# A change to a kernel

A Trainium2 kernel in Tile. Each change is traced through the code before it is run; then its result is given, and at the end why.

## The inputs

From the reference program:

~~~python
D_MODEL = 1024
BATCH = 1
SEQ = 512
DEPTH = 1
CHUNK = 64
N_MEM = 256
A_HEADS = 8
A_HEAD_DIM = 64
A_WIDTH = A_HEADS * A_HEAD_DIM
DECAY_LORA = 64
AAA_LORA = 64
GATE_LORA = 128
LNX_EPS = 64e-5
B_BLOCKS = 8
B_WIDTH = 512
B_BLOCK_DIM = B_WIDTH // B_BLOCKS
B_CONV = 4
LRU_C = 8.0
X_HEADS = 4
X_HEAD_DIM = D_MODEL // X_HEADS
D_FF = 2816
FFN_CONV = 3
NORM_EPS = 1e-6
RWKV_COLS = 3 * A_WIDTH + DECAY_LORA + AAA_LORA + GATE_LORA
P_IN = RWKV_COLS + 2 * B_WIDTH + 2 * D_MODEL
kernel_name = "hybrid_rwkv7_rglru_gated_block"
~~~

The reference program's inputs, by name, type and shape:

~~~text
x: float32 [1, 512, 1024]
mem: float32 [1, 256, 1024]
norm_mix_g: float32 [1, 1024]
w_in: float32 [1, 1024, 4864]
b_in: float32 [1, 4864]
mu_shift: float32 [1, 1792]
w0: float32 [1, 512]
w_lora_up: float32 [1, 64, 512]
a0: float32 [1, 512]
a_lora_up: float32 [1, 64, 512]
g_lora_up: float32 [1, 128, 512]
k_k: float32 [1, 512]
k_a: float32 [1, 512]
r_k: float32 [1, 8, 64]
lnx_g: float32 [1, 512]
lnx_b: float32 [1, 512]
w_branch_a: float32 [1, 512, 1024]
conv_b_w: float32 [1, 4, 512]
conv_b_b: float32 [1, 512]
w_rg_a: float32 [1, 8, 64, 64]
b_rg_a: float32 [1, 512]
w_rg_x: float32 [1, 8, 64, 64]
b_rg_x: float32 [1, 512]
lru_lambda: float32 [1, 512]
w_branch_b: float32 [1, 512, 1024]
w_mix_out: float32 [1, 1024, 1024]
norm_x_g: float32 [1, 1024]
norm_mem_g: float32 [1, 1024]
w_cq: float32 [1, 1024, 1024]
w_ckv: float32 [1, 1024, 2048]
w_co: float32 [1, 1024, 1024]
norm_ffn_g: float32 [1, 1024]
w_ffn_in: float32 [1, 1024, 5632]
ffn_conv_w: float32 [1, 3, 2816]
ffn_conv_b: float32 [1, 2816]
w_ffn_out: float32 [1, 2816, 1024]
norm_final_g: float32 [1024]
~~~

## The kernel

This version passes the check below. Parts that the changes do not touch are left out, as marked.

~~~python
import math
from contextlib import ExitStack, nullcontext
from itertools import chain, islice
import concourse.bass as bass
import concourse.tile as tile
from concourse import mybir
from concourse._compat import with_exitstack
F32 = mybir.dt.float32
F32R = mybir.dt.float32r
AF = mybir.ActivationFunctionType
ALU = mybir.AluOpType
AX = mybir.AxisListType
PSUM = bass.MemoryType.PSUM
DRAM = bass.MemoryType.DRAM
P = 128
T = 512
D = 1024
KB = D // P
NMEM = 256
NH = 8
HD = 64
NC = T // HD
NPAIR = NH // 2
FB = 2816 // P
# ... lines 25 to 47 stand in the diff
q_ps2_0:10 o_ps2 q_ps2_0 q_ps2_1:18 o_ps3 q_ps2_1 q_ps3_0:16 sc_ps2_0 sc_ps2_1 q_ps3_0:14 sc_ps2_2 prT_ps2:2
sc_ps2_3 prT_ps2:2 q_ps3_0:16 prT_ps2 q_ps3_0 q_ps3_1:16 o_ps4 q_ps3_1:16 o_ps5 q_ps3_1 co_ps0:16 sc_ps3_0
sc_ps3_1 co_ps0:14 sc_ps3_2 prT_ps3:2 sc_ps3_3 prT_ps3:2 co_ps0:6 co_ps4:10 prT_ps3 co_ps4:10 o_ps6 co_ps4:12
o_ps7 co_ps4:4 co_ps0:6 co_ps4:6 co_ps0 co_ps4 co_ps1
""".split()
PV_LAYOUT = [
    ("b_in", 38), ("mu", 14), ("w0", 4), ("a0", 4), ("k_k", 4), ("k_a", 4), ("r_k", 4),
    ("lnx_g", 4), ("lnx_b", 4), ("cbw", 16), ("cbb", 4), ("b_ga", 4), ("b_gx", 4), ("lam", 4),
# ... lines 56 to 65 left out
def hybrid_block_kernel(ctx: ExitStack, tc: tile.TileContext, xT_d, mT_d, pv_d, cst_d, win_d, wk_d, wv_d,
                        lup_d, gup_d, rga_d, rgx_d, wba_d, wbb_d, wmix_d, wq_d, wo_d, wfi_d, wfo_d, out_d):
    nc = tc.nc
    V, S = nc.vector, nc.scalar
    class Products:
        def __init__(self):
            self.made = {}
        def log(self, out, ins):
            self.made.setdefault(out.tensor.source_name, []).append(ins.ins)
            return ins
        def matmul(self, out, *args, **kw):
            return self.log(out, nc.tensor.matmul(out, *args, **kw))
        def transpose(self, out, *args):
            return self.log(out, nc.tensor.transpose(out, *args))
        def arrange(self, order):
            last = None
            for item in order:
                name, _, n = item.partition(":")
                tiles = [t for t in self.made if t == name or t.startswith(name + "_")]
                left = sorted((i for t in tiles for i in self.made[t]), key=lambda i: int(i.name.split("-")[1]))
# ... lines 86 to 88 left out
                for i in take:
                    if last is not None:
                        tc.add_manual_dep(i, last.name, mybir.DependencyInfo(
                            mybir.DependencyClass.NoSync, mybir.DependencyReason.DATA), reason="order of products")
                    last = i
    PE = Products()
    wp = ctx.enter_context(tc.tile_pool(name="wp", bufs=3))
# ... lines 96 to 110 left out
    ident = cst[:, 0:P]
    bones = cst[:, P:2 * P]
    smask = cst[:, 2 * P:2 * P + T]
    scmask = cst[:, 2 * P + T:]
    def par(name, i, n=1):
        o = PV[name][0]
        return pv[:, o + i:o + i + n]
    def parall(name):
# ... lines 119 to 124 stand in the diff
        return hi[:, at:at + 1024], wp.tile([P, 1024], F32R, tag="wl", name=f"{name}_l{g}")
    def stream(dram, name, between=None, order=None, at=0):
        for g in order or range(dram.shape[0]):
            with tc.high_priority():
                raw = wp.tile([P, 1024], F32, tag="wr", name=f"{name}_r{g}", bufs=4)
                n = 512 if len(wdma) < 2 else 1024
                ins = nc.sync.dma_start(raw, dram[g])
                if between is not None:
                    tc.keep_in_program_order(ins)
                    between(0)
                elif len(wdma) == 1:
                    tc.add_manual_dep(ins.ins, mdma[-1].ins.name, mybir.DependencyInfo(
                        mybir.DependencyClass.NoSync, mybir.DependencyReason.DATA), reason="order of the loads")
                wdma.append(ins)
# ... lines 139 to 145 stand in the diff
            yield hi, lo
    nraw = [0]
    def raw_tile(shape, name):
        nraw[0] += 1
        if nraw[0] > 5 and nraw[0] % 5 == 0:
            return pc.tile(shape, F32, tag="wr", name=name, bufs=1)
        return wp.tile(shape, F32, tag="wr", name=name, bufs=4)
    def stream_quarters(srcs, name):
        for g, src in enumerate(srcs):
            with tc.high_priority():
                raw = raw_tile([P, 2, T], f"{name}_r{g}")
                wdma.append(nc.sync.dma_start(raw, src))
                hi, lo = (t.rearrange("p (n f) -> p n f", n=2) for t in weight_tiles(name, g, OFF))
                S.copy(hi, raw)
                V.tensor_tensor(lo, raw, hi.bitcast(F32), ALU.subtract)
            for i in range(2):
                yield hi[:, i], lo[:, i]
    class Units:
        def __init__(self, dram, name, order=None, at=0):
            self.dram, self.name, self.it, self.left = dram, name, None, 0
            self.order, self.at = order, at
        def fill(self, between=None):
            if self.it is None:
                self.it = stream(self.dram, self.name, between, self.order, self.at)
            self.hi, self.lo = next(self.it)
            self.left, self.i = 8, 0
        def next(self):
# ... lines 173 to 177 left out
            return self.hi[:, i * P:(i + 1) * P], self.lo[:, i * P:(i + 1) * P]
    def sum_exact(ps, blocks, src, pool, tag, name):
        hi = pool.tile(list(src.shape), F32R, tag=tag, name=f"{name}_h", bufs=2)
        lo = pool.tile(list(src.shape), F32R, tag=tag, name=f"{name}_l", bufs=2)
        S.copy(hi, src)
        V.tensor_tensor(lo, src, hi.bitcast(F32), ALU.subtract)
        PE.matmul(ps, blocks, hi, start=True, stop=False)
        PE.matmul(ps, blocks, lo, start=False, stop=True)
    def mm3(ps, lh, ll, rh, rl, start, stop, **kw):
        first = PE.matmul(ps, lh, rh, start=start, stop=False, **kw)
        PE.matmul(ps, lh, rl, start=False, stop=False, **kw)
        PE.matmul(ps, ll, rh, start=False, stop=stop, **kw)
        return first
    sums = iter(())
    def sum_behind(ins, n=1):
        for put in islice(sums, n):
            tc.add_manual_dep(tc.keep_in_program_order(put()).ins, ins.ins.name, mybir.DependencyInfo(
                mybir.DependencyClass.Sync, mybir.DependencyReason.DATA), reason="pace of the sums")
    def dense_lo_last(ps, units, rhs, nkb):
        w = [units.next() for _ in range(nkb)]
        for kb in range(nkb):
            for i in range(2):
                PE.matmul(ps, w[kb][0], rhs(kb)[i], start=kb == i == 0, stop=False)
        for kb in range(nkb):
            PE.matmul(ps, w[kb][1], rhs(kb)[0], start=False, stop=kb == nkb - 1)
    def dense(ps, units, rhs, nkb, nsum=0):
        n = min(ps.shape[-1], T // 2)
        for kb in range(nkb):
            wh, wl = units.next()
            rh, rl = rhs(kb)
            for o in range(0, ps.shape[-1], n):
                ins = mm3(ps[:, o:o + n], wh, wl, rh[:, o:o + n], rl[:, o:o + n],
                          kb == 0 and o == 0, kb == nkb - 1, skip_group_check=o > 0)
            if kb * nsum % nkb < nsum:
                sum_behind(ins)
        return ins
# ... lines 214 to 229 left out
    def rsqrt(out, src, scale, bias, load=True):
        if load:
            ins = ln_exp_set()
            with tc.issue_after(ins.ins):
# ... lines 234 to 238 left out
    class Tables:
# ... lines 240 to 244 left out
        def queue(self, f):
            if self.last is None:
                self.last = tc.keep_in_program_order(f())
            else:
                with tc.issue_after(self.last.ins):
# ... lines 250 to 264 left out
    def rstd_bc(out, ssq, n, pool=None, scratch=None, load=True, split=None, **kw):
        ps = rw_ps("rs_ps", pool, **kw)
        if split is None:
            PE.matmul(ps[:, :n], ones, ssq, start=True, stop=True)
        else:
            sum_exact(ps[:, :n], onesr, ssq, *split)
# ... lines 271 to 276 left out
    with tc.tile_pool(name="p0", bufs=1, reuse_waits="tile") as p0:
        wake = rw_ps("wake")
        with tc.high_priority():
            for i in range(NWAKE):
                PE.matmul(wake, onesr, onesr.unsqueeze(1).to_broadcast([P, 4, P]), start=True, stop=True)
# ... lines 282 to 285 left out
        mraw = p0.tile([P, KB, NMEM], F32, name="mraw")
# ... lines 287 to 293 left out
        def split_m(k):
            g = gm[:, k:k + 1]
            hi = S.activation(m2[:, 0, k, :], mraw[:, k, :], AF.Identity, scale=g)
# ... lines 297 to 329 left out
        def k_out(m):
            kt = p0.tile([P, NMEM], F32, tag="kt", name=f"kt{m}", bufs=8)
            ins = V.tensor_tensor(kt, k_ps[m], rm, ALU.mult)
# ... lines 333 to 367 left out
        for hf in range(2):
            pss = [(mm_ps if hf else rw_ps)(f"v_ps{hf}_{i}") for i in range(2)]
            for k2 in range(4):
                wh, wl = next(st)
                for kk in range(2):
                    kb = 2 * k2 + kk
                    rh, rl = wh[:, kk * T:(kk + 1) * T], wl[:, kk * T:(kk + 1) * T]
                    for i in range(2):
                        sl = slice(i * P, (i + 1) * P)
                        mm3(pss[i], m2[:, 0, kb, sl], m2[:, 1, kb, sl], rh, rl, kb == 0, kb == KB - 1)
            if hf == 0:
                x_norm()
            for i in range(2):
                vt = p0.tile([P, T], F32, tag="vt", name=f"vt{hf}_{i}", bufs=2)
                S.activation(vt, pss[i], AF.Copy, scale=rmc[:, i:i + 1])
                nc.scalar.dma_start(dV[i, :, hf * T:(hf + 1) * T], vt)
        with tc.issue_after(wdma[-1].ins):
            nc.sync.dma_start(cst, cst_d)
        with tc.issue_after(last_k.ins):
# ... lines 387 to 437 left out
    SLOT = {"s1": 0, "s2": 1, "s4": 2, "s3": 3}
    dS = [dr.tile([NQ, P, 4, T], F32, name=f"dS{b}") for b in range(FB // NQ)]
    def w_sums():
# ... lines 441 to 450 left out
        for b in range(nb + 1):
            for k in range(4):
                if b < nb:
                    yield (put(b, "s1", (2, 1), False), put(b, "s1", (2, 2)),
                           put(b, "s3", (2, 1), False), put(b, "s3", (1, 1)))[k]
                if b and k < 2:
                    yield (put(b - 1, "s4", "s2", False), put(b - 1, "s4", (1, 2)))[k]
                elif b < nb and k > 1:
                    yield (put(b, "s2", "s1", False), put(b, "s2", (1, 1)))[k - 2]
    HB = FB // 2
# ... lines 461 to 470 left out
    dO = {(n, m): dr.tile([P, HB * P], F32, name=f"dO{n}_{m}") for n in ("s1", "s2", "s3") for m in range(MQ)}
    def out_sums(names):
# ... lines 473 to 476 left out
        for n in names:
            for m in range(MQ):
                if n == "s1":
                    yield from runs(n, m, 2, 1)
                    yield from runs(n, m, 2, 2, **add)
                elif n == "s2":
                    yield lambda m=m: nc.gpsimd.dma_start(dO["s2", m], dO["s1", m])
                    yield from runs(n, m, 1, 1, **add)
                elif n == "s3":
                    yield from runs(n, m, 2, 1)
                    yield from runs(n, m, 1, 1, **add)
                else:
                    yield from runs("s2", m, 1, 2, **add)
    pa_ctx = ExitStack()
    pa = pa_ctx.enter_context(tc.tile_pool(name="pa", bufs=1, reuse_waits="tile"))
    BZ = pa.tile([P, NPAIR * NC, P], F32, tag="AR", name="BZ")
    KBt = big.tile([P, NPAIR, 2 * NC, HD], F32, tag="x16", name="KBt")
    vT = pa.tile([P, NPAIR, T], F32, name="vT")
# ... lines 495 to 497 left out
    tp = tp_ctx.enter_context(tc.tile_pool(name="tp", bufs=1, reuse_waits="tile"))
    rg = tp.tile([P, 2, 4, P], F32, name="rg")
    nc.gpsimd.memset(rg, 0.0)
    sums = chain(w_sums(), out_sums(("s1", "s2", "s3")))
    for i, dd in enumerate((rga_d, rgx_d)):
        for e in range(2):
            with tc.issue_after(wdma[-1].ins):
                nc.sync.dma_start(rg[e * HD:(e + 1) * HD, i, :, e * HD:(e + 1) * HD],
# ... lines 506 to 508 left out
    pp = pp_ctx.enter_context(tc.tile_pool(name="pp", bufs=1, reuse_waits="tile"))
    lraw = [pp.tile([P, T], F32, tag="pk", name=f"lraw{i}", bufs=2) for i in range(2)]
    lhi = pp.tile([P, 2, T], F32R, name="lhi")
    llo = [tp.tile([P, T], F32R, tag="ga", name=f"llo{i}", bufs=2) for i in range(2)]
    half = (slice(0, HD), slice(HD, P))
    for i in range(2):
        with tc.issue_after(wdma[-1].ins):
            nc.sync.dma_start(lraw[i], lup_d[i])
    uin = Units(win_d, "win", at=OFF)
# ... lines 518 to 524 stand in the diff
        last_in = dense(ps, uin, lambda kb: (h2[:, 0, kb, :], h2[:, 1, kb, :]), KB, NSUM.get(i, 0))
        return ps
    def evac_shift(ps, blk, out):
        q = pp.tile([P, T], F32, tag="q", name=f"q{blk}", bufs=2)
        V.tensor_copy(q[:, 0:1], qb[:, blk:blk + 1])
        S.activation(q[:, 1:T], ps[:, 0:T - 1], AF.Identity, scale=par("mu", blk), bias=par("b_in", blk))
        V.scalar_tensor_tensor(out, ps, omu[:, blk:blk + 1], q, ALU.mult, ALU.add)
    tab = Tables()
    twpa = pp.tile([P, T], F32, tag="pr", name="twpa", bufs=3)
    evac_shift(inproj(12), 12, twpa)
    tab(twpa[0:64, :], twpa[0:64, :], AF.Tanh)
    pwa = [pp.tile([P, T], F32R, name=f"pwa{i}") for i in range(2)]
    for i in range(2):
        hs, oh = half[i], half[1 - i]
        S.copy(pwa[i][hs], twpa[hs])
        V.tensor_tensor(pwa[i][oh], twpa[hs], pwa[i][hs].bitcast(F32), ALU.subtract)
        S.copy(lhi[:, i], lraw[i])
        V.tensor_tensor(llo[i], lraw[i], lhi[:, i].bitcast(F32), ALU.subtract)
    evac_shift(inproj(13), 13, sgx)
    tab(sgx, sgx, AF.Sigmoid)
    tc.keep_in_program_order(S.copy(bonesr, bones))
    def prep(j):
        sl = slice(j * P, (j + 1) * P)
        psw, psa = rw_ps(f"psw{j}"), rw_ps(f"psa{j}")
        for i, ps in enumerate((psw, psa)):
            PE.matmul(ps, lhi[:, i, sl], pwa[i], start=True, stop=False)
            PE.matmul(ps, llo[i][:, sl], pwa[i], start=False, stop=True)
        L = pp.tile([P, T], F32, tag="L", name=f"L{j}")
        tab(L, psw, AF.Sigmoid, bias=par("w0", j))
        at = pp.tile([P, T], F32, tag="at", name=f"at{j}")
        tab(at, psa, AF.Sigmoid, bias=par("a0", j))
        V.tensor_tensor_scan(L, smask, L, 0.0, ALU.mult, ALU.add)
        Pp = pp.tile([P, NC, HD + 1], F32, tag="Pp", name=f"Pp{j}")
        V.memset(Pp[:, :, 0:1], 1.0)
        tab(Pp[:, :, 1:], L.rearrange("p (c t) -> p c t", t=HD), AF.Exp, scale=-C0)
        tab(L, L, AF.Exp, scale=C0)
        V.tensor_copy(PC[:, j, :], Pp[:, :, HD])
        return at, L, Pp
    def prep2(j, pk, pr, at, Pi, Pp):
        c3 = lambda a: a.rearrange("p (c t) -> p c t", t=HD)
        kk = pp.tile([P, T], F32, tag="kk", name=f"kk{j}")
        S.activation(kk, pk, AF.Copy, scale=par("k_k", j))
        sq = pp.tile([P, T], F32, tag="q", name=f"sq{j}", bufs=2)
        S.activation(sq, kk, AF.Square)
        ps = rw_ps(f"ss{j}")
        sum_exact(ps, bonesr, sq, tp, "xb", f"ss{j}")
        tab.rsqrt(sq, ps, 1.0, eps[:, 2:3])
        V.scalar_tensor_tensor(kk, sq, 1e12, kk, ALU.min, ALU.mult)
        jc = slice(j * NC, (j + 1) * NC)
        for e in range(2):
            hs = half[e]
            V.scalar_tensor_tensor(AK[hs, e, jc, 0:HD], c3(kk)[hs], -1.0, Pp[hs, :, 0:HD], ALU.mult, ALU.mult)
        V.tensor_tensor(kk, kk, at, ALU.mult)
        S.activation(at, at, AF.Identity, scale=par("k_a", j), bias=oka[:, j:j + 1])
        V.tensor_tensor(pk, pk, at, ALU.mult)
        for e in range(2):
            hs = half[e]
            V.tensor_tensor(KBt[hs, j, e::2, :], c3(kk)[hs], c3(Pi)[hs], ALU.mult)
            V.tensor_tensor(KBt[hs, j, 1 - e::2, :], c3(pk)[hs], c3(Pi)[hs], ALU.mult)
        for e in range(2):
            hs = half[e]
            V.tensor_tensor(AK[hs, e, jc, HD:P], c3(pr)[hs], Pp[hs, :, 1:], ALU.mult)
    def bonus_terms(j, pk, pr):
        V.scalar_tensor_tensor(pr, pr, par("r_k", j), pk, ALU.mult, ALU.mult)
        nc.scalar.dma_start(dBo[j], pr)
    def bonus(j, hi, lo, after):
        ps = rw_ps(f"bo{j}")
        with tc.issue_after(after.ins):
            PE.matmul(ps, bonesr, hi, start=True, stop=False)
            PE.matmul(ps, bonesr, lo, start=False, stop=True)
        bt = tp.tile([P, T], F32, tag="xb", name=f"bs{j}", bufs=2)
        V.tensor_tensor(bt, ps, vT[:, j, :], ALU.mult)
        S.activation(bt, bt, AF.Identity, bias=par("lnx_b", j))
        nc.scalar.dma_start(dBo[j], bt)
    def kb_cols(j, hs, c):
        return KBt[hs, j, 2 * c:2 * c + 2, :].rearrange("p a t -> p (a t)")
    def scores(j):
        m3 = scmask.unsqueeze(1).to_broadcast([P, 4, P])
        for cg in range(2):
            i0 = j * NC + cg * 4
            i4 = slice(i0, i0 + 4)
            pss = [rw_ps(f"sc{j}_{cg}_{e}") for e in range(2)]
            for i in range(4):
                for e in range(2):
                    PE.matmul(pss[e][:, i * P:(i + 1) * P], kb_cols(j, half[e], cg * 4 + i), AK[half[e], e, i0 + i, :],
                              start=True, stop=True)
            for e in range(2):
                hs, oh = half[e], half[1 - e]
                p3 = pss[e].rearrange("p (c t) -> p c t", t=P)
                V.tensor_tensor(AK[oh, e, i4, :], p3[oh], m3[oh], ALU.mult)
                V.tensor_tensor(BZ[hs, i4, HD:P], p3[hs, :, HD:P], m3[hs, :, HD:P], ALU.mult)
                S.copy(BZ[hs, i4, 0:HD], p3[hs, :, 0:HD])
        for e in range(2):
            with tc.high_priority(offset=1000000):
                for b in range(2):
                    o = HD * e + 32 * b
                    nc.sync.dma_start(dM[b, e * 32 + j * NC:e * 32 + (j + 1) * NC].rearrange("i s t -> s i t"),
                                      BZ[o:o + 32, j * NC:(j + 1) * NC, 32 * b:32 * b + 32])
    def gate_block(b):
        ps = inproj(22 + b)
        sg = tp.tile([P, T], F32, tag="st", name=f"gs{b}", bufs=2)
        tab(sg, ps, AF.Sigmoid, bias=par("b_in", 22 + b))
        nc.scalar.dma_start(dG[b], sg)
    for jp in range(2):
        js = (2 * jp, 2 * jp + 1)
        pks, prs = {}, {}
        for j in js:
            pks[j] = pp.tile([P, T], F32, tag="pk", name=f"pk{j}", bufs=2)
            evac_shift(inproj(4 + j), 4 + j, pks[j])
        for j in js:
            prs[j] = pp.tile([P, T], F32, tag="pr", name=f"pr{j}", bufs=3)
            evac_shift(inproj(j), j, prs[j])
        for j in js:
            evac_shift(inproj(8 + j), 8 + j, vT[:, j, :])
        for j in js:
            if j == 3:
                for i in IN_REST[:NEARLY]:
                    gate_block(i - 22)
            at, L, Pp = prep(j)
            prep2(j, pks[j], prs[j], at, L, Pp)
            scores(j)
            bonus_terms(j, pks[j], prs[j])
    pp_ctx.close()
    pq_ctx = ExitStack()
    pq = pq_ctx.enter_context(tc.tile_pool(name="pq", bufs=1, reuse_waits="tile"))
    bhi = pq.tile([P, NPAIR, T], F32R, tag="YB", name="bhi")
    blo = [tp.tile([P, T], F32R, tag=("ga", "gx")[j % 2], name=f"blo{j}", bufs=2) for j in range(NPAIR)]
    for j in range(NPAIR):
        bt = tp.tile([P, T], F32, tag="xb", name=f"bt{j}", bufs=2)
        nc.scalar.dma_start(bt, dBo[j])
        S.copy(bhi[:, j, :], bt)
# ... lines 656 to 663 stand in the diff
        Zt = pz.tile([P, 32, 32], F32, name="Zt")
        Zn = pz.tile([P, 32, 32], F32, name="Zn")
        zz = pz.tile([P, 31 * 31], F32, name="zz")
        with tc.high_priority(offset=1000000):
            for b in range(2):
# ... lines 669 to 678 stand in the diff
            nc.sync.dma_start(dZt, Zt[0:HD])
            for b in (1, 0):
                nc.sync.dma_start(dZ[b], Zn[b * HD:(b + 1) * HD])
    pz_ctx = ExitStack()
    pz = pz_ctx.enter_context(tc.tile_pool(name="pza", bufs=1, reuse_waits="tile"))
    ZA = pz.tile([P, 32, 32], F32, name="ZA")
    for e in range(2):
        nc.gpsimd.memset(BZ[HD * e + 32:HD * e + 64, :, 0:32], 0.0)
    rows = [[slice(HD * e + 32 * b, HD * e + 32 * b + 32) for e in range(2)] for b in range(2)]
# ... lines 688 to 696 left out
    for i0 in (0, 16):
        psh = [rw_ps(f"zh{i0}_{e}") for e in range(2)]
        Hs = [pz.tile([P, 16, 32], F32, tag="Hs", name=f"Hs{i0}_{e}", bufs=2) for e in range(2)]
        pso = [rw_ps(f"zo{i0}_{e}") for e in range(2)]
        for i in range(16):
            for e in range(2):
                r, k = rows[0][e], rows[1][e]
                PE.matmul(psh[e][k, i * 32:(i + 1) * 32], BZ[r, i0 + i, 32:64], ZA[r, i0 + i, :],
# ... lines 705 to 708 left out
        for i in range(16):
            for e in range(2):
                r, k = rows[0][e], rows[1][e]
                PE.matmul(pso[e][r, i * 32:(i + 1) * 32], Hs[e][k, i, :], BZ[k, i0 + i, 32:64],
                          start=True, stop=True)
        for e, copy in enumerate((S.copy, V.tensor_copy)):
            r = rows[0][e]
            copy(BZ[r, i0:i0 + 16, 32:64], pso[e][r].rearrange("p (i t) -> p i t", t=32))
# ... lines 717 to 721 left out
    ch = ch_ctx.enter_context(tc.tile_pool(name="ch", bufs=1, reuse_waits="tile"))
# ... lines 723 to 725 left out
    V.scalar_tensor_tensor(centre, bones, -1.0 / HD, ident, ALU.mult, ALU.add)
    yT = vT
    j3 = lambda a: a.rearrange("p (j i) -> p j i", i=HD)
# ... lines 729 to 731 left out
    def rows_v(c):
        UV = ch.tile([P, 2, NPAIR, HD], F32, tag="UV", name=f"UV{c}", bufs=2)
        ps = ch_ps(f"vr{c}", "kv")
        for j in range(NPAIR):
            for e in range(2):
                hs, oh = half[e], half[1 - e]
                PE.matmul(ps[oh, j * HD:(j + 1) * HD], vT[hs, j, c * HD:(c + 1) * HD], centre[hs, hs],
                          start=True, stop=True)
        for e in range(2):
            oh = half[1 - e]
            S.copy(UV[oh, e], j3(ps[oh, 0:256]))
        return UV
    def rows_kb(c):
        KBr = ch.tile([P, NPAIR, P], F32, tag="KBr", name=f"KBr{c}", bufs=2)
        ps = ch_ps(f"kbr{c}", "kv")
        for j in range(NPAIR):
            PE.transpose(ps[:, j * P:(j + 1) * P], kb_cols(j, slice(0, P), c), ident)
        S.copy(KBr, ps.rearrange("p (j i) -> p j i", i=P))
# ... lines 750 to 756 stand in the diff
        psx = ch_ps(f"x{c}", "xu")
        for j in range(NPAIR):
            for e in range(2):
                PE.matmul(psx[half[e], j * HD:(j + 1) * HD], AK[:, e, j * NC + c, 0:HD], UV[:, e, j, :],
                          start=True, stop=True)
        Xs = ch.tile([P, NPAIR, HD], F32, tag="Xs", name=f"Xs{c}", bufs=2)
        pin(V.tensor_copy(Xs, j3(psx[:, 0:256])))
        psy = ch_ps(f"y{c}", "y")
        for j in range(NPAIR):
            for e in range(2):
                PE.matmul(psy[half[e], j * HD:(j + 1) * HD], UV[:, e, j, :], AK[:, e, j * NC + c, HD:P],
                          start=(j == 0), stop=False)
        psu = [ch_ps(f"u{c}_{e}", ("xu", "s")[e]) for e in range(2)]
        for j in range(NPAIR):
            for e in range(2):
                hs = half[e]
                PE.matmul(psu[e][hs, j * HD:(j + 1) * HD], BZ[hs, j * NC + c, 0:HD], Xs[hs, j, :],
                          start=True, stop=True)
        S.copy(UV[half[0], 0], j3(psu[0][half[0], 0:256]))
        pin(V.tensor_copy(UV[half[1], 1], j3(psu[1][half[1], 0:256])))
        if not last:
            nUV = rows_v(c + 1)
# ... lines 779 to 787 stand in the diff
                PE.matmul(psy[hs, j * HD:(j + 1) * HD], UV[hs, e, j, :], BZ[hs, j * NC + c, HD:P],
                          start=False, stop=(j == NPAIR - 1))
        if not last:
            nKB = rows_kb(c + 1)
            Sn = ch.tile([P, NPAIR, HD], F32, tag="Sn", name=f"Sn{c}", bufs=2)
            pin(V.tensor_tensor(Sn, j3(pss[:, 0:256]), pc_b(c), ALU.mult))
            for e in range(2):
                hs = half[e]
# ... lines 796 to 799 left out
        if c < NC - 2:
            SP = ch.tile([P, NPAIR, HD], F32, tag="SP", name=f"SP{c}", bufs=2)
            for e in range(2):
                hs = half[e]
                V.tensor_tensor(SP[hs], nUV[hs, e], pc_b(c + 1)[hs], ALU.mult)
        S.copy(yT[:, :, c * HD:(c + 1) * HD], j3(psy[:, 0:256]))
        return nUV, nKB, SP
    with tc.high_priority(offset=1000000):
        UV, KBr, SP = rows_v(0), rows_kb(0), None
        for e in range(2):
            V.memset(UV[half[e], e], 0.0)
        for c in range(NC):
            UV, KBr, SP = chunk(c, UV, KBr, SP)
    ya2 = pa.tile([P, 2, 4, T], F32R, tag="AR", name="ya2")
    def group_norm(hf, jp, ps, psg):
        n = T // 2
        ts = slice(hf * n, (hf + 1) * n)
        js = slice(2 * jp, 2 * jp + 2)
        nm = f"{hf}_{jp}"
        bo = ch.tile([P, 2, n], F32, tag="bo", name=f"bo{nm}", bufs=2)
        nc.scalar.dma_start(bo, dBo[js, :, ts].rearrange("j p t -> p j t"))
        y2 = ch.tile([P, 2, n], F32, tag="y2", name=f"y2{nm}", bufs=2)
        S.activation(y2, yT[:, js, ts], AF.Square)
        p3 = ps.rearrange("p (j t) -> p j t", j=2)
        sum_exact(ps, bonesr, y2.rearrange("p j t -> p (j t)"), tp, "xb", f"gv{nm}")
        tab.rsqrt(y2, p3, 1.0 / HD, eps[:, 1:2])
        g3 = psg.rearrange("p (j t) -> p j t", j=2)
        for i in range(2):
            j = 2 * jp + i
            PE.matmul(g3[:, i, :], gup[:, j * P:(j + 1) * P], sgx[:, ts], start=True, stop=True)
        V.tensor_tensor(y2, yT[:, js, ts], y2, ALU.mult)
        for i in range(2):
            j = 2 * jp + i
            V.scalar_tensor_tensor(y2[:, i, :], y2[:, i, :], par("lnx_g", j), bo[:, i, :], ALU.mult, ALU.add)
        V.tensor_tensor(yT[:, js, ts], y2, g3, ALU.mult)
    def split_ya(hf, jp):
        ts = slice(hf * 256, (hf + 1) * 256)
        js = slice(2 * jp, 2 * jp + 2)
        S.copy(ya2[:, 0, js, ts], yT[:, js, ts])
        V.tensor_tensor(ya2[:, 1, js, ts], yT[:, js, ts], ya2[:, 0, js, ts].bitcast(F32), ALU.subtract)
    def px_gates(b):
        ps = inproj(14 + b)
# ... lines 842 to 846 left out
        V.tensor_tensor(xb[:, 0:3], xb[:, 0:3], ccor[:, :, b], ALU.subtract)
        psa = rw_ps(f"ga{b}", prg, tag="rg")
        PE.matmul(psa, rg[:, 0, b, :], xb, start=True, stop=True)
        psx = rw_ps(f"gx{b}", prg, tag="rg")
        PE.matmul(psx, rg[:, 1, b, :], xb, start=True, stop=True)
# ... lines 852 to 865 left out
        V.tensor_tensor_scan(YB[:, b, :], ga, xb, 0.0, ALU.mult, ALU.add)
    def py_block(b):
        ps = inproj(18 + b)
        ge = tp.tile([P, T], F32, tag="st", name=f"ge{b}", bufs=2)
        with tc.high_priority():
            tab(ge, ps, AF.Gelu_apprx_tanh, bias=par("b_in", 18 + b))
            V.tensor_tensor(YB[:, b, :], YB[:, b, :], ge, ALU.mult)
    pair = []
# ... lines 874 to 888 stand in the diff
        else:
            gate_block(i - 22)
    for jp in range(2):
        group_norm(1, jp, ch_ps(f"gv1_{jp}", ("xu", "y")[jp]), ch_ps(f"gg1_{jp}", ("s", "kv")[jp]))
        split_ya(0, jp)
    for jp in range(2):
        split_ya(1, jp)
# ... lines 896 to 899 left out
    for b in range(4):
        yb = YB[:, b, :]
        with tc.high_priority():
            S.copy(yb2[:, 0, b, :], yb)
            V.tensor_tensor(yb2[:, 1, b, :], yb, yb2[:, 0, b, :].bitcast(F32), ALU.subtract)
    ub = Units(wbb_d, "wbb", at=OFF)
# ... lines 906 to 916 left out
    ua = Units(wba_d, "wba", at=OFF)
    for m in range(KB):
# ... lines 919 to 925 left out
        V.tensor_tensor(mg2[:, 1, m, :], ga, mg2[:, 0, m, :].bitcast(F32), ALU.subtract)
# ... lines 927 to 929 left out
    def residual(ps, m, prev, ssq, hout, gname, pool, first):
# ... lines 931 to 933 left out
        V.scalar_tensor_tensor(hout[:, 1, m, :], xr[:, m, :], g, hout[:, 0, m, :].bitcast(F32),
                               ALU.mult, ALU.subtract)
# ... lines 936 to 941 left out
    um = Units(wmix_d, "wmix", at=OFF)
# ... lines 943 to 955 left out
    pk = pk_ctx.enter_context(tc.tile_pool(name="pk", bufs=1, reuse_waits="tile"))
    K2 = pk.tile([P, 2, KB, NMEM], F32R, name="K2")
    def probs(hd):
        return pk.tile([P, 2, 2, T], F32R, tag="prT", name=f"prT{hd}", bufs=2)
    prT0 = probs(0)
    rxn = pk.tile([P, 48], F32, name="rxn")
# ... lines 962 to 965 left out
    for i in range(4):
        PE.matmul(psc[:, i:i + 1], ssx[:, i * P:(i + 1) * P], ones[:, 0:1], start=True, stop=True)
# ... lines 968 to 971 left out
    V2 = pk.tile([P, 2, 2, D], F32R, name="V2")
    def load_kv(what, i):
        copies = []
        for h in range(2):
            kv = pk.tile([P, T], F32, tag="kv", name=f"kv{what}{i}_{h}", bufs=KVB)
            if what == "K":
                ks = slice(4 * i + 2 * h, 4 * i + 2 * h + 2)
                hi, lo = K2[:, 0, ks], K2[:, 1, ks]
                kv = kv.rearrange("p (m n) -> p m n", n=NMEM)
                nc.scalar.dma_start(kv, dK[ks].rearrange("m p n -> p m n"))
            else:
                cs = slice(h * T, (h + 1) * T)
                hi, lo = V2[:, 0, i, cs], V2[:, 1, i, cs]
                nc.scalar.dma_start(kv, dV[i, :, cs])
            copies.append((hi, lo, kv))
        return copies
    def split_kv(copies, behind=None):
        for hi, lo, kv in copies:
            with tc.issue_after(behind.ins) if behind is not None else nullcontext():
                S.copy(hi, kv)
            V.tensor_tensor(lo, kv, hi.bitcast(F32), ALU.subtract)
# ... lines 993 to 996 left out
    uq = Units(wq_d, "wq", at=OFF)
    def q_head(hd, nsum=2):
        q2 = pk.tile([P, 2, 2, T], F32R, tag="q2", name=f"q2_{hd}", bufs=2)
        for i in range(2):
# ... lines 1001 to 1003 left out
            V.tensor_tensor(q2[:, 1, i, :], ps, q2[:, 0, i, :].bitcast(F32), ALU.subtract)
        return q2
    def attend(hd, q2):
        prT = probs(hd) if hd else prT0
        prps = [rw_ps(f"prT_ps{hd}_{i}", pat, "prT", bufs=2) for i in range(2)]
        for tt in range(4):
            sl = slice(tt * P, (tt + 1) * P)
            ps = rw_ps(f"sc_ps{hd}_{tt}", pat, "sc", bufs=2)
            for i in range(2):
                kb = 2 * hd + i
                PE.matmul(ps[:, :NMEM], q2[:, 0, i, sl], K2[:, 0, kb, :], start=(i == 0), stop=False)
                PE.matmul(ps[:, :NMEM], q2[:, 0, i, sl], K2[:, 1, kb, :], start=False, stop=False)
                PE.matmul(ps[:, :NMEM], q2[:, 1, i, sl], K2[:, 0, kb, :], start=False, stop=(i == 1))
            st = pk.tile([P, 4], F32, tag="smst", name=f"smst{hd}_{tt}", bufs=4)
            V.tensor_reduce(st[:, 0:1], ps[:, :NMEM], AX.X, ALU.max)
            V.tensor_tensor(st[:, 1:2], st[:, 0:1], nrx[:, tt:tt + 1], ALU.mult)
            ex = pk.tile([P, NMEM], F32, tag="ex", name=f"ex{hd}_{tt}", bufs=3)
# ... lines 1021 to 1024 left out
            for i in range(2):
                PE.transpose(prps[i][:, sl], ex[:, i * P:(i + 1) * P], ident)
        for i in range(2):
            last["p"] = S.copy(prT[:, 0, i, :], prps[i])
            V.tensor_tensor(prT[:, 1, i, :], prps[i], prT[:, 0, i, :].bitcast(F32), ALU.subtract)
# ... lines 1030 to 1048 left out
    H = T // 2
    pr = ctx.enter_context(tc.tile_pool(name="pr", bufs=1, side="right", reuse_waits="tile"))
# ... lines 1051 to 1053 left out
    pr.tile([P, 8], F32, name="pad")
# ... lines 1055 to 1063 left out
    order = [0, 4, 1, 5, 2, 6, 3, 7]
# ... lines 1065 to 1098 left out
    pf = ctx.enter_context(tc.tile_pool(name="pf", bufs=1, space=PSUM, reuse_waits="tile"))
# ... lines 1100 to 1107 left out
    def product(n, out, start, nsum=0):
        wh, wl = next(wq)
        b = hop[RHS[n]]
        for i in range(4):
            sl = slice(i * P, (i + 1) * P)
            ins = mm3(out, wh[:, sl], wl[:, sl], b[:, 0, i, :], b[:, 1, i, :], start and i == 0, i == 3,
# ... lines 1114 to 1194 left out
    for i in (1, 2):
        gsets[i] = [big.tile([P, 8, 2, H], F32R, tag=f"act16_{i - 1}", name=f"go{i}_8"),
                    pr.tile([P, 3, 2, H], F32R, tag=f"hr{i - 1}", name=f"go{i}_3")]
    K4 = range(0, HB, 4)
    out_order = [(m, k) for m in range(MQ) for k in range(HB)]
    def out_weights():
        flat = []
        for n in ("A11", "A12", "s1", "s2", "s3", "A22", "s4"):
            for m, k in out_order:
                if n[0] == "A":
                    p, i = out_units(m, int(n[1]), int(n[2]))[k]
                    flat.append((p, wfo_d[p], i))
                else:
                    flat.append(((n, m), dO["s2" if n == "s4" else n, m], k))
        for g in range(0, len(flat), 8):
            units = flat[g:g + 8]
            n = len(units) * P
            with tc.high_priority():
                raw = raw_tile([P, 1024], f"wfo_r{g // 8}")
                k = 0
                while k < len(units):
# ... lines 1216 to 1219 left out
                    nc.sync.dma_start(raw[:, k * P:e * P], src[:, i * P:(i + e - k) * P])
                    k = e
                hi, lo = weight_tiles("wfo", g // 8, OFF)
                S.copy(hi[:, :n], raw[:, :n])
                V.tensor_tensor(lo[:, :n], raw[:, :n], hi[:, :n].bitcast(F32), ALU.subtract)
            for k in range(len(units)):
                yield hi[:, k * P:(k + 1) * P], lo[:, k * P:(k + 1) * P]
    uf = out_weights()
    def out_product(n, i, out, start, done, nsum=0):
        for m, k in out_order:
            wh, wl = next(uf)
            g = gsets[i][k // 8][:, k % 8]
            ins = mm3(out[m], wh, wl, g[:, 0, :], g[:, 1, :], start and k == 0, k == HB - 1,
                      skip_group_check=not start)
            if m * HB + k < nsum:
                sum_behind(ins)
# ... lines 1236 to 1240 left out
    with tc.issue_after(gelu.ins):
        ln_exp_set()
    V.scalar_tensor_tensor(sso, sso, 1e-6 * D / P, sso, ALU.mult, ALU.mult)
    ro = pr.tile([P, T], F32, tag="hr2", name="ro")
# ... lines 1245 to 1248 left out
    p1, p5 = ([t[:, c] for t in ts for c in cols] for ts in (sn1, sn5))
# ... lines 1250 to 1265 left out
    def final(ts, sq, nb, tag):
        n = ts.stop - ts.start
        pss = rw_ps(f"rs_ps{ts.start}", pf, tag, bufs=4)
        PE.matmul(pss[:, :n], ones, sso[:, ts], start=True, stop=False)
        PE.matmul(pss[:, :n], ones, sq, start=False, stop=True)
        if nb < KB:
            rsqrt(ro[:, ts], pss[:, :n], 1.0 / D, 0.0, load=False)
            for m in range(0, KB, nb):
                ms = slice(m, m + nb)
                V.tensor_tensor(xr[:, ms, ts], xr[:, ms, ts], ro[:, ts].unsqueeze(1).to_broadcast([P, nb, n]),
# ... lines 1276 to 1279 left out
        S.activation(ro[:, ts], pss[:, :n], AF.Ln, scale=1.0 / D)
        S.activation(rp, ro[:, ts], AF.Exp, scale=-0.5)
        S.activation(ro[:, ts], ro[:, ts], AF.Exp, scale=-0.5)
        for eng, r, m, w in ((nc.gpsimd, ro[:, ts], KB - NPOOL, NPOOL), (V, rp, 0, 3), (V, rp, 3, KB - NPOOL - 3)):
            ms = slice(m, m + w)
            eng.tensor_tensor(xr[:, ms, ts], xr[:, ms, ts], r.unsqueeze(1).to_broadcast([P, w, n]), ALU.mult)
# ... lines 1286 to 1289 left out
    def c21(m):
        sq = ffn_out(X[m], None, ALU.subtract, MQ + m, cols[0], last=m == MQ - 1)
# ... lines 1292 to 1302 left out
    out_product("A11", 0, X, True, lambda m: S.copy(p1[m], X[m]), 12)
    for k in K4:
        ks = slice(k, min(k + 4, HB))
        V.scalar_tensor_tensor(g1(ks, 1), g2(ks, 2), -1.0, g1(ks, 1), ALU.mult, ALU.subtract)
        split_g(0, lambda ks: g1(ks, 1), k)
    out_product("A12", 1, [t[:, 0:H] for t in YZ], True,
                lambda m: ffn_out(YZ[m][:, 0:H], p1[m], ALU.add, m, cols[0]))
    prepare(1, lambda ks: g2(ks, 2))
    out_product("s1", 2, [t[:, H:T] for t in YZ], True, lambda m: S.copy(p5[m], YZ[m][:, H:T]))
    prepare(2, lambda ks: g1(ks, 2))
    out_product("s2", 0, X, False,
                lambda m: V.tensor_tensor(xr[:, m, cols[1]], xr[:, m, cols[1]], X[m], ALU.add))
    for put in out_sums(("s4",)):
        tc.keep_in_program_order(put())
    for k in K4:
        ks = slice(k, min(k + 4, HB))
        V.scalar_tensor_tensor(g1(ks, 1), g1(ks, 1), -1.0, g2(ks, 1), ALU.mult, ALU.subtract)
        split_g(0, lambda ks: g1(ks, 1), k)
    out_product("s3", 2, X, False, lambda m: ffn_out(X[m], p5[m], ALU.subtract, MQ + m, cols[1]))
# ... lines 1322 to 1327 stand in the diff
    f = np.float32
    def cols(w, kdim, order=None):
        k, m = w.shape
        u = w.reshape(k // P, P, m // P, P).transpose(2, 0, 1, 3)
        if order is not None:
            u = u[order]
        u = u.reshape(-1, 8, P, P).transpose(0, 2, 1, 3)
        return np.ascontiguousarray(u.reshape(-1, P, 1024))
# ... lines 1336 to 1351 left out
    cst[:, 2 * P:2 * P + T] = (np.arange(T) % HD != 0).astype(f)
    s = np.arange(HD)[:, None]
    t = np.arange(HD)[None, :]
    half = np.concatenate([(s < t), (s <= t)], axis=1).astype(f)
    cst[:, 2 * P + T:] = np.concatenate([half, half], axis=0)
# ... lines 1357 to 1361 left out
    return [
# ... lines 1363 to 1365 left out
        ("win", cols(I["w_in"][0], D, IN_ORDER)),
# ... lines 1367 to 1374 left out
def kernel(**inputs):
# ... lines 1376 to 1380 left out
    for name, a in _lay(inputs):
        arrays[f"in_{name}"] = a
        args.append(nc.dram_tensor(f"in_{name}", a.shape, mybir.dt.from_np(a.dtype), kind="ExternalInput").ap())
    args.append(nc.dram_tensor("out", (P, KB, T), F32, kind="ExternalOutput").ap())
# ... lines 1385 to 1389 left out
~~~

## The check

Each version is built for the chip and then run in the instruction-level simulator with its race detector on. The run must end, and the outputs must be finite and agree with the reference within bounds. A version can fail by a data race, a semaphore race, a deadlock, NaN or inf, wrong values, a read of memory that it has not written, or a refusal by the build. The simulator fills memory that was never written with NaN and refuses most reads of bytes that still belong to an earlier tile. Tile gives a tile its slot at its first write; tiles of one tag take their slots in the order in which the code first writes them, while other ready work may be reordered; a deadlock over slots is found when the kernel is built.

## Change 1, to the kernel above

~~~diff
--- before.py
+++ after.py
@@ -25,23 +25,25 @@
 C0 = math.exp(-0.5)
 IN_RWKV = [12, 13, 4, 5, 0, 1, 8, 9, 6, 7, 2, 3, 10, 11]
 IN_REST = [22, 23, 24, 25, 26, 27, 28, 29, 30, 31, 32, 33, 34, 35, 36, 37, 14, 15, 16, 17, 18, 19, 20, 21]
-NEARLY = 3
+NEARLY = 1
 NMID = 10
 NWAKE = 18
 KNORM = 5
 NPOOL = 2
 KVB = 5
+ZCASTS = ((5, 20), (12, 21), (17, 22), (21, 23), (24, 24), (26, 25), (28, 26), (30, 27))
 IN_ORDER = IN_RWKV + IN_REST
 ORDER = """
-in_ps4 in_ps5 in_ps0 in_ps1 in_ps8 in_ps9 psw0 psa0 ss0 in_ps6 in_ps7 in_ps2:6 sc0 in_ps2:12 psw1 psa1 in_ps2:18
-ss1 in_ps2 in_ps3 in_ps10:30 sc1 in_ps10 in_ps11 psw2 psa2 ss2 in_ps22 in_ps23 in_ps24:6 sc2 in_ps24 psw3 psa3
-ss3 in_ps25 in_ps26 in_ps27:30 sc3 in_ps27 in_ps28 bo0 in_ps29 bo1 in_ps30 bo2 in_ps31 bo3 in_ps32 in_ps33
-in_ps34 in_ps35 in_ps36 in_ps37 in_ps14 in_ps15:42 ga0 in_ps15 in_ps16:2 gx0 in_ps16:38 ga1 in_ps16:6 zh0 gx1
-in_ps16 in_ps17:4 zo0 zh16 in_ps17:10 zo16 in_ps17:10 vr0 in_ps17 x0 y0:8 kbr0 u0 vr1 s0 y0 kbr1 ga2 x1 y1:8 u1
-vr2 s1 y1 kbr2 gx2 x2 y2:8 u2 vr3 s2 y2 kbr3 ga3 x3 y3:8 u3 vr4 s3 y3 kbr4 gx3 x4 y4:8 u4 vr5 s4 y4 kbr5 x5 y5:8
-u5 vr6 s5 y5 kbr6 x6 y6:8 u6 vr7 s6 y6 kbr7 x7 y7:8 in_ps18:6 u7 in_ps18:12 y7 in_ps18 in_ps19:24 gv0_0 in_ps19
-gg0_0 gv0_1 in_ps20:24 gg0_1 in_ps20 in_ps21 gv1_0 gg1_0 gg1_1 yb_ps0:18 yb_ps1:10 gv1_1 yb_ps1:8 yb_ps0 yb_ps1
-yb_ps2 yb_ps3 yb_ps4 yb_ps5 yb_ps6 yb_ps7 ya_ps0 ya_ps1 ya_ps2 ya_ps3 ya_ps4 ya_ps5 ya_ps6 ya_ps7 mix_ps0
+in_ps4 in_ps5 psw0 psa0 in_ps0 ss0 in_ps1 in_ps8 sc0 in_ps9 psw1 psa1 ss1 in_ps6 in_ps7 in_ps2:12 sc1 in_ps2
+psw2 psa2 ss2 in_ps3 in_ps10 in_ps11:36 sc2 in_ps11 in_ps22 psw3 psa3 ss3 in_ps23 in_ps24:24 sc3 in_ps24 in_ps25
+in_ps26 in_ps27 in_ps28 bo0 in_ps29 bo1 in_ps30 bo2 in_ps31 bo3 in_ps32 in_ps33 in_ps34 in_ps35 in_ps36 in_ps37
+in_ps14:24 zh0 in_ps14 zo0 zh16 in_ps15:18 zo16 in_ps15:18 vr0 in_ps15 x0 y0:8 kbr0 in_ps16:12 u0 vr1 ga0
+in_ps16:12 s0 y0 kbr1 gx0 in_ps16:12 x1 y1:8 in_ps16:12 u1 vr2 ga1 in_ps17:12 s1 y1 kbr2 gx1 in_ps17:12 x2 y2:8
+in_ps17:12 u2 vr3 in_ps17:12 s2 y2 kbr3 ga2 in_ps18:12 x3 y3:8 gx2 in_ps18:12 u3 vr4 in_ps18:12 s3 y3 kbr4
+in_ps18:12 x4 y4:8 ga3 in_ps19:12 u4 vr5 gx3 in_ps19:12 s4 y4 kbr5 in_ps19:12 x5 y5:8 in_ps19:12 u5 vr6
+in_ps20:12 s5 y5 kbr6 in_ps20:12 x6 y6:8 in_ps20:12 u6 vr7 in_ps20:12 s6 y6 kbr7 gv0_0 in_ps21:12 x7 y7:8 gg0_0
+in_ps21:12 u7 gv0_1 in_ps21:12 y7 gg0_1 in_ps21:12 yb_ps0:18 yb_ps1:18 gv1_0 gg1_0 yb_ps0 yb_ps1 yb_ps2:6 gv1_1
+gg1_1 yb_ps2 yb_ps3 yb_ps4 yb_ps5 yb_ps6 yb_ps7 ya_ps0 ya_ps1 ya_ps2 ya_ps3 ya_ps4 ya_ps5 ya_ps6 ya_ps7 mix_ps0
 mix_ps1 mix_ps2 mix_ps3 mix_ps4 mix_ps5 mix_ps6 mix_ps7 q_ps0_0:32 rxc_ps q_ps0_0 q_ps0_1 q_ps1_0:24 sc_ps0_0
 sc_ps0_1 q_ps1_0 q_ps1_1:4 sc_ps0_2 prT_ps0:2 q_ps1_1:8 sc_ps0_3 prT_ps0:2 q_ps1_1:18 prT_ps0 q_ps1_1:10 o_ps0
 q_ps1_1 o_ps1 q_ps2_0:4 sc_ps1_0 sc_ps1_1 q_ps2_0:16 sc_ps1_2 prT_ps1:2 sc_ps1_3 prT_ps1:2 q_ps2_0:16 prT_ps1
@@ -119,6 +121,7 @@
         o, w = PV[name]
         return pv[:, o:o + w]
     wdma, mdma, casts = [], [], []
+    lows = {}
     OFF = 32
     def weight_tiles(name, g, at):
         hi = wp.tile([P, 1024 + 4 * OFF], F32R, tag="wh", name=f"{name}_h{g}")
@@ -139,7 +142,8 @@
                 hi, lo = weight_tiles(name, g, at)
                 for o in range(0, 1024, n):
                     casts.append(S.copy(hi[:, o:o + n], raw[:, o:o + n]))
-                    V.tensor_tensor(lo[:, o:o + n], raw[:, o:o + n], hi[:, o:o + n].bitcast(F32), ALU.subtract)
+                    lows[name, g] = V.tensor_tensor(lo[:, o:o + n], raw[:, o:o + n], hi[:, o:o + n].bitcast(F32),
+                                                    ALU.subtract)
                     if between is not None and o == 0:
                         between(1)
                 between = None
@@ -518,7 +522,7 @@
     last_in = None
     NSUM = {12: 1, 13: 1, 4: 1, 5: 1, 0: 1, 1: 1, 8: 1, 9: 1, 6: 2, 7: 2, 2: 2, 3: 2, 10: 2, 11: 2,
             22: 2, 23: 1, 27: 1, 28: 1, 29: 1, 31: 1, 32: 1, 33: 1, 34: 1, 35: 1, 36: 1,
-            37: 1, 17: 2, 18: 2, 19: 3, 20: 2, 21: 1}
+            37: 1, 16: 3, 17: 3, 18: 3, 19: 3, 20: 3, 21: 2}
     def inproj(i):
         nonlocal last_in
         ps = mm_ps(f"in_ps{i}")
@@ -656,8 +660,9 @@
         V.tensor_tensor(blo[j], bt, bhi[:, j, :].bitcast(F32), ALU.subtract)
     for k, i in enumerate(IN_REST[NEARLY:NMID]):
         gate_block(i - 22)
-        if k > 2:
-            bonus(k - 3, bhi[:, k - 3, :], blo[k - 3], last_in)
+        j = k + NEARLY - 6
+        if j >= 0:
+            bonus(j, bhi[:, j, :], blo[j], last_in)
     YB = pq.tile([P, 4, T], F32, tag="YB", name="YB")
     with tc.tile_pool(name="pz", bufs=1, reuse_waits="tile") as pz:
         Nm = pz.tile([P, 32, 32], F32, name="Nm")
@@ -669,10 +674,12 @@
                 nc.sync.dma_start(Nm[b * HD:(b + 1) * HD], dM[b])
         V.memset(Zt, 0.0)
         V.memset(Zt.rearrange("p a b -> p (a b)")[:, 0:1024:33], 1.0)
+        steps = []
         for s in range(30, -1, -1):
             n = 31 - s
             t3 = zz[:, 0:n * n].rearrange("p (a b) -> p a b", b=n)
-            V.tensor_tensor(t3, Zt[:, s + 1:, s + 1:], Nm[:, s:s + 1, s + 1:].to_broadcast([P, n, n]), ALU.mult)
+            steps.append(V.tensor_tensor(t3, Zt[:, s + 1:, s + 1:], Nm[:, s:s + 1, s + 1:].to_broadcast([P, n, n]),
+                                         ALU.mult))
             V.tensor_reduce(Zt[:, s + 1:, s:s + 1], t3, AX.X, ALU.add)
         V.tensor_copy(Zn, Zt.rearrange("p a b -> p b a"))
         with tc.high_priority(offset=1000000):
@@ -750,7 +757,6 @@
         return KBr
     def pc_b(c):
         return PC[:, :, c].unsqueeze(2).to_broadcast([P, NPAIR, HD])
-    paces = []
     def chunk(c, UV, KBr, SP):
         last = c == NC - 1
         nUV = nKB = None
@@ -779,9 +785,8 @@
             pss = ch_ps(f"s{c}", "s")
             for j in range(NPAIR):
                 for e in range(2):
-                    ins = PE.matmul(pss[half[e], j * HD:(j + 1) * HD], KBr[:, j, half[e]], UV[:, e, j, :],
-                                    start=True, stop=True)
-            paces.append(ins)
+                    PE.matmul(pss[half[e], j * HD:(j + 1) * HD], KBr[:, j, half[e]], UV[:, e, j, :],
+                              start=True, stop=True)
         for j in range(NPAIR):
             for e in range(2):
                 hs = half[e]
@@ -874,15 +879,12 @@
     for i in IN_REST[NMID:]:
         if i < 18:
             pair.append(px_gates(i - 14))
-            if i == 17:
-                for ins in paces:
-                    sum_behind(ins)
             if len(pair) == 2:
                 for p in pair:
                     px_scan(*p)
                 pair = []
         elif i < 22:
-            if i == 19:
+            if i == 21:
                 for jp in range(2):
                     group_norm(0, jp, rw_ps(f"gv0_{jp}", prg, "rg"), rw_ps(f"gg0_{jp}", prg, "rg"))
             py_block(i - 18)
@@ -1322,6 +1324,9 @@
     out_product("A22", 0, X, False, c21)
     out_product("s4", 1, [t[:, H:T] for t in YZ], False, c12)
     PE.arrange(ORDER)
+    for n, g in ZCASTS:
+        tc.add_manual_dep(steps[n].ins, lows["win", g].ins.name, mybir.DependencyInfo(
+            mybir.DependencyClass.NoSync, mybir.DependencyReason.DATA), reason="order of the casts")
 def _lay(inputs):
     import numpy as np
     I = {k: np.asarray(v) for k, v in inputs.items()}
~~~

### Trace

1. The diff, hunk by hunk:
   - `NEARLY` goes from 3 to 1 and `ZCASTS` is added. `ORDER` gets a new interleaving of the TensorE instructions for `in_ps*`, `psw*`, `psa*`, `ss*`, `sc*`, `zh*`, the chunk products, the gates and `gv*`/`gg*`.
   - `lows` is added and filled in `stream` under keys `(name, g)`.
   - `NSUM` has new counts for 16 to 18, 20 and 21.
   - The bonus index becomes `j = k + NEARLY - 6`.
   - `steps` collects the 31 multiplies of the Z recurrence.
   - `paces` and its `sum_behind` loop are removed.
   - `group_norm(0, ...)` moves from `i == 19` to `i == 21` (PSUM tag `rg`).
   - After `PE.arrange(ORDER)`, eight NoSync edges run from `lows["win", g]` to `steps[n]`.

2. `NEARLY` and the bonus. `IN_REST[:1]` is `[22]`, emitted at `j == 3` before `prep(3)`. The order has `in_ps22 psw3`, which agrees. `IN_REST[1:10]` is 23 to 31 with k = 0..8, so j = k - 5. The first call is k = 5, i = 28, j = 0; the last is k = 8, i = 31, j = 3. The old code reached the same pairs (k - 3 with i starting at 25). The order has `in_ps28 bo0 ... in_ps31 bo3`. Closed: all four bonuses are made, each behind its own `last_in`.

3. Counts in `ORDER`. One `in_ps` has 8 kb times 2 halves times 3 products, so 48 instructions. `in_ps16` through `in_ps21` each appear four times with `:12`, which is 48. `in_ps15` has 18 + 18 and a rest of 12; `in_ps14` has 24 and a rest; `in_ps24` has 24 and a rest; `in_ps2` has 12 and a rest; `in_ps11` has 36 and a rest. Nothing is lost.

4. The sums. The old counts for 17 to 21 were 2+2+3+2+1 = 10, plus 7 from `paces` (chunks 0 to 6), giving 17. The new ones for 16 to 21 are 3·5+2 = 17. The same number of `put` calls is drawn from the iterator before the later phases, so the values in `dS` and `dO` keep their makers. Closed by the arithmetic.

5. The cast edges. Keys 20 to 27 exist, because `uin` is a `Units` over `win_d`, and `IN_ORDER` has 38 entries. Group 27 is block 35. Could `steps[30]` wait on a cast that itself waits on Z? The cast of group 27 needs a slot of tag `wh` (3 buffers), freed by products of group 24, block 32. In `ORDER`, block 32 stands before `in_ps14:24 zh0`, and Z's results are first used at `zh0`. `steps[5]` to `steps[30]` therefore have no path back through these edges. The edges are NoSync on one engine (both are VectorE), and the vector queue is a strict FIFO, as the Trainium skill's TensorE page states. No cycle.

6. Tag `rg`. The code makes ga0, gx0, ga1, gx1, ga2, gx2, ga3, gx3, then gv0_0, gg0_0, gv0_1, gg0_1. The new order lists them in the same sequence. `gv0_0` stands after `y3`, and the first half of `yT` is chunks 0 to 3. Consistent.

7. The early part of `ORDER`: `in_ps4 in_ps5 psw0 psa0 in_ps0 ss0 in_ps1 in_ps8 sc0 in_ps9`. By data, `psw0` needs `pwa`, `lhi` and `llo`, made from block 12. `ss0` needs `kk` from `pk4`, and `sc0` needs `pr0`, from `in_ps0`. By data alone the order works.

8. Does it work by slots too? `sq = pp.tile([P, T], F32, tag="q", name=f"sq{j}", bufs=2)` shares tag `q` with `q = pp.tile([P, T], F32, tag="q", name=f"q{blk}", bufs=2)` of `evac_shift`. The loop over `jp` is unchanged: for jp = 0 it evacuates 4, 5, 0, 1, 8, 9 and only then calls `prep(0)` and `prep2(0, ...)`. The first writes in this tag are thus, in code order: q12, q13, q4, q5, q0, q1, q8, q9, sq0, sq1, q6, and so on.

9. Walk the two slots. q12 and q13 take them, then q4 and q5, then q0 and q1. q8 replaces the first tile freed and q9 the next. sq0 must be first written after q9, and at that moment at most one earlier tile may still be live. So q1 is released, and one of q8 and q9 as well.

10. What releases q1? Its last reader is `V.scalar_tensor_tensor(out, ps, omu[...], q, ...)` with ps = `in_ps1`, and its second write is `S.activation(q[:, 1:T], ps[:, 0:T - 1], ...)`. Both need all of `in_ps1`. Likewise q8 needs `in_ps8`. The write of column 0 from `qb` does not wait for the product, but the release does.

11. What does `ss0` need? `S.activation(sq, kk, AF.Square)` writes sq0, and `sum_exact(ps, bonesr, sq, tp, "xb", ...)` reads it for the two products of `ss0`. So `ss0` comes after sq0, which comes after the release of q1, which comes after `in_ps1`. `arrange` chains each instruction behind the previous one with `tc.add_manual_dep(i, last.name, ...)`, and `ORDER` puts `ss0` before `in_ps1`. That closes a cycle: ss0 → in_ps1 → evacuation of block 1 → slot of `q` → sq0 → ss0.

12. Might another slot break it? The old order had `in_ps8 in_ps9 psw0 psa0 ss0`, where all evacuations precede sq0. Its `in_ps7` before `ss1` only delays the evacuation of block 7 and needs no product for sq1. The old order respects the tag and the new one does not. The same shape recurs at `ss2 in_ps3 in_ps10`: sq2 follows q3, q10 and q11 in the code.

13. Weighing. Counts, bonus indices, sums, cast edges and the `rg` tag hold. The cycle over tag `q` does not depend on timing: two slots, code order of first writes, and a fixed order of TensorE instructions that asks for sq0 before block 1 exists. No data is computed wrongly before that; scheduling runs out of ready work when `ss0` is next on TensorE. The forecast is a deadlock over slots, found at the build.

Verdict before the run: it deadlocks (chance of passing: 10 in 100).

### Result

The version deadlocked.

~~~text
DeadlockException: Deadlock detected!
Tile Pp1_1373 (needed by I-1374, InstMemset from kernel.py::562) is waiting for a slot of tag 'Pp' of pool 'pp' (bufs=1); all of that tag's slots are held by Pp0_1292.
Tile kk1_1379 (needed by I-1380, InstActivation from kernel.py::570) is waiting for a slot of tag 'kk' of pool 'pp' (bufs=1); all of that tag's slots are held by kk0_1298.
Tile win_h8_1446 (needed by I-1448, InstTensorCopy from kernel.py::144) is waiting for a slot of tag 'wh' of pool 'wp' (bufs=3); all of that tag's slots are held by win_h5_1104, win_h6_1164, win_h7_1224.
Tile q9_1277 (needed by I-1278, InstTensorCopy from kernel.py::533) is waiting for a slot of tag 'q' of pool 'pp' (bufs=2); all of that tag's slots are held by q1_1157, q8_1217.
Tile win_r12_1691 (needed by I-1692, InstDMACopy from kernel.py::134) is waiting for a slot of tag 'wr' of pool 'wp' (bufs=4); all of that tag's slots are held by win_r10_1568, win_r11_1630, win_r8_1444, win_r9_1506.
If the tiles on a line above must be live at the same time, raise bufs= for their tag or give some of them another tag.
  line 1390, in kernel: with tile.TileContext(nc) as tc:
~~~

## Trying a fix

Steps 8 to 12 found it: `q9_1277` waits while `q1_1157` and `q8_1217` hold tag `q`, and `ss0` stands before `in_ps1`. `sq` must leave that queue; its square can use `KBt[:, j, 0:NC, :]`, which `prep2` overwrites only afterwards. This also mends `ss2`.

~~~diff
--- before.py
+++ after.py
@@ -569,5 +569,5 @@
         kk = pp.tile([P, T], F32, tag="kk", name=f"kk{j}")
         S.activation(kk, pk, AF.Copy, scale=par("k_k", j))
-        sq = pp.tile([P, T], F32, tag="q", name=f"sq{j}", bufs=2)
+        sq = KBt[:, j, 0:NC, :].rearrange("p a t -> p (a t)")
         S.activation(sq, kk, AF.Square)
         ps = rw_ps(f"ss{j}")
~~~

Tag `q` then holds only evacuations, in product order, so `ss0` and `ss2` need no later block. The view has 8 times 64, or 512, columns and takes no new space; each `ssj` follows `sc` of the previous pair, so even shared tracking of all of `KBt` would add no cycle. The risks are an unprinted holder of `x16` and a later slot cycle around `yb_ps0` and `gv1_0`. Passing is somewhat likelier than not. Chance of passing: 70 in 100.

The patched version passed the check.

The run confirms that taking `sq` out of tag `q` lets the build order `ss0` and `ss2` as the change asks; nothing was run on a chip. This cures the fault and keeps the new `ORDER`. It gives up only the separation of `sq` from `KBt`, now first written earlier. "each `ssj` follows `sc` of the previous pair" holds for `ss1` to `ss3`; `ss0` has no earlier one. The `x16` risk did not show.

## Why change 1 failed

The deciding rule: tiles of one tag take their slots in the order in which the code first writes them, as the check text says, and when all of the tag's slots are held, a tile takes one only when an earlier holder has released it. With two slots, a tile can be first written only when at most one earlier tile of its tag is still live, so no product that needs it may stand before the products which those releases need. Before the change `ORDER` placed `in_ps9` before `ss0` and `in_ps11` before `ss2`, so each evacuation's product came first.

On a chip. The build stops while the instructions are being ordered, so no program exists and nothing reaches a chip.

The trace in hindsight. The forecast of a deadlock was right, and steps 8, 10 and 12 hold.

Step 9 is false in "So q1 is released, and one of q8 and q9 as well": sq0 needs any two of q1, q8 and q9 released, and q1 may be the one still live. Step 11 repeats this when it puts sq0 after the release of q1. The cycle stands, since `in_ps1`, `in_ps8` and `in_ps9` all follow `ss0`.

Step 7 is false about two sources. Only `pwa` is made from block 12, while `lhi` and `llo` are made from `lraw`, loaded from `lup_d`. The `kk` of `ss0` comes from the tile `pk0`, filled from `in_ps4`; there is no tile `pk4`. Neither slip touches the forecast.

The shape that step 12 finds at `ss2` was not run alone; the one edited line serves every `j`, so it is gone from the patched version too.

The recounts of 48 products, 17 sums and the bonus pairs hold. The deadlock did not test the cast edges or the sums. The patched version passed with both in place, though neither was tested alone.

To carry over. When a forced order of TensorE products is rewritten, list the first writes of each shared tag in code order. With n slots, a tile can be first written only when at most n - 1 of the tiles before it are still live. Check that no product needing it stands before the products which those releases need.
